# Reordering the attention loop on the tensor and vector engines: dense groups beside the probability transposes, and the probability split beside the next block's scores

A Trainium2 kernel in raw Bass, reviewed for correctness before it was run.

## The reference

~~~python
import jax, jax.numpy as jnp
from jax import lax
import numpy as np
D_MODEL = 1024
BATCH = 1
SEQ = 256
DEPTH = 1
DEC_BATCH = 1
DEC_SEQ = 1024
PAST_LEN = 128
N_ATT_HEADS = 16
N_KV_GROUPS = 4
ATT_HEAD_DIM = D_MODEL // N_ATT_HEADS
ATT_WIDTH = N_ATT_HEADS * ATT_HEAD_DIM
KV_WIDTH = N_KV_GROUPS * ATT_HEAD_DIM
WINDOW = 128
BLOCK = 128
N_MLSTM_HEADS = 4
MLSTM_WIDTH = D_MODEL
MLSTM_HEAD_DIM = MLSTM_WIDTH // N_MLSTM_HEADS
CHUNK = 128
FORGET_BIAS = 3.0
D_FF = 2816
CONV_WIDTH = 3
EPS = 1e-6
SPLIT_SIZES = (ATT_WIDTH, KV_WIDTH, KV_WIDTH,
               MLSTM_WIDTH, MLSTM_WIDTH, MLSTM_WIDTH, MLSTM_WIDTH,
               2 * N_MLSTM_HEADS, 2 * N_MLSTM_HEADS, 2 * D_MODEL)
IN_WIDTH = int(sum(SPLIT_SIZES))
SPLIT_POINTS = tuple(int(c) for c in np.cumsum(SPLIT_SIZES)[:-1])
kernel_name = "hybrid_bidir_mlstm_swa_encoder"
F32 = jnp.float32
def rmsnorm(x, w):
    xf = x.astype(F32)
    y = xf * lax.rsqrt(jnp.mean(xf * xf, axis=-1, keepdims=True) + EPS)
    return (y * w.astype(F32)).astype(x.dtype)
def alibi_slopes(n_heads):
    return 2.0 ** (-8.0 * jnp.arange(1, n_heads + 1, dtype=F32) / n_heads)
def windowed_gqa_attention(q, k, v, sink):
    B, S, H, hd = q.shape
    G = k.shape[2]
    R = H // G
    nb = S // BLOCK
    qb = q.reshape(B, nb, BLOCK, G, R, hd)
    def windows(t):
        tb = t.reshape(B, nb, BLOCK, G, hd)
        pad = jnp.zeros((B, 1, BLOCK, G, hd), t.dtype)
        tp = jnp.concatenate([pad, tb, pad], axis=1)
        return jnp.concatenate([tp[:, :-2], tp[:, 1:-1], tp[:, 2:]], axis=2)
    kw = windows(k)
    vw = windows(v)
    rel = (jnp.arange(3 * BLOCK)[None, :] - BLOCK) - jnp.arange(BLOCK)[:, None]
    in_window = jnp.abs(rel) <= WINDOW
    alibi = (-alibi_slopes(H)[:, None, None] * jnp.abs(rel).astype(F32)[None]).reshape(G, R, BLOCK, 3 * BLOCK)
    sink_g = sink.astype(F32).reshape(G, R)
    scale = hd ** -0.5
    def block_fn(args):
        j, qj, kj, vj = args
        kpos = j * BLOCK - BLOCK + jnp.arange(3 * BLOCK)
        valid = in_window & ((kpos >= 0) & (kpos < S))[None, :]
        s = jnp.einsum('bqgrd,bkgd->bgrqk', qj.astype(F32), kj.astype(F32)) * scale + alibi
        s = jnp.where(valid, s, -jnp.inf)
        sink_col = jnp.broadcast_to(sink_g[None, :, :, None, None], s.shape[:-1] + (1,))
        p = jax.nn.softmax(jnp.concatenate([s, sink_col], axis=-1), axis=-1)[..., :-1]
        o = jnp.einsum('bgrqk,bkgd->bqgrd', p, vj.astype(F32))
        return o.astype(qj.dtype)
    out = lax.map(block_fn, (jnp.arange(nb), jnp.moveaxis(qb, 1, 0),
                             jnp.moveaxis(kw, 1, 0), jnp.moveaxis(vw, 1, 0)))
    return jnp.moveaxis(out, 0, 1).reshape(B, S, H * hd)
def mlstm_chunkwise(q, k, v, log_i, log_f):
    B, H, S, dh = q.shape
    nc = S // CHUNK
    def to_chunks(t):
        return jnp.moveaxis(t.reshape((B, H, nc, CHUNK) + t.shape[3:]), 2, 0)
    lower = jnp.tril(jnp.ones((CHUNK, CHUNK), dtype=bool))
    def step(carry, xs):
        C, n, m = carry
        qc, kc, vc, li, lf = xs
        b = jnp.cumsum(lf, axis=-1)
        d = b[..., :, None] - b[..., None, :] + li[..., None, :]
        d = jnp.where(lower, d, -jnp.inf)
        m_inter = b + m[..., None]
        m_t = jnp.maximum(m_inter, jnp.max(d, axis=-1))
        w_inter = jnp.exp(m_inter - m_t)
        a = jnp.einsum('bhtd,bhsd->bhts', qc, kc) * jnp.exp(d - m_t[..., None])
        num = w_inter[..., None] * jnp.einsum('bhtd,bhde->bhte', qc, C) + jnp.einsum('bhts,bhse->bhte', a, vc)
        den = w_inter * jnp.einsum('bhtd,bhd->bht', qc, n) + jnp.sum(a, axis=-1)
        h = num / jnp.maximum(jnp.abs(den), jnp.exp(-m_t))[..., None]
        b_last = b[..., -1]
        g = b_last[..., None] - b + li
        m_new = jnp.maximum(b_last + m, jnp.max(g, axis=-1))
        decay = jnp.exp(b_last + m - m_new)
        wk = jnp.exp(g - m_new[..., None])[..., None] * kc
        C_new = decay[..., None, None] * C + jnp.einsum('bhsd,bhse->bhde', wk, vc)
        n_new = decay[..., None] * n + jnp.sum(wk, axis=-2)
        return (C_new, n_new, m_new), h
    init = (jnp.zeros((B, H, dh, dh), F32), jnp.zeros((B, H, dh), F32), jnp.zeros((B, H), F32))
    _, hs = lax.scan(step, init, (to_chunks(q), to_chunks(k), to_chunks(v),
                                  to_chunks(log_i), to_chunks(log_f)))
    return jnp.moveaxis(hs, 0, 2).reshape(B, H, S, dh)
def bidirectional_mlstm(mq, mk, mv, mo, mi, mf, norm_w):
    B, S, _ = mq.shape
    Hm, dh = N_MLSTM_HEADS, MLSTM_HEAD_DIM
    def heads(t):
        return jnp.transpose(t.astype(F32).reshape(B, S, Hm, dh), (0, 2, 1, 3))
    q = heads(mq)
    k = heads(mk) * (dh ** -0.5)
    v = heads(mv)
    li = jnp.transpose(mi.astype(F32).reshape(B, S, 2, Hm), (2, 0, 3, 1))
    lf = jax.nn.log_sigmoid(jnp.transpose(mf.astype(F32).reshape(B, S, 2, Hm), (2, 0, 3, 1)) + FORGET_BIAS)
    h_fwd = mlstm_chunkwise(q, k, v, li[0], lf[0])
    flip = lambda t: jnp.flip(t, axis=2)
    h_bwd = flip(mlstm_chunkwise(flip(q), flip(k), flip(v), jnp.flip(li[1], -1), jnp.flip(lf[1], -1)))
    h = jax.nn.sigmoid(heads(mo)) * (h_fwd + h_bwd)
    h = h * lax.rsqrt(jnp.mean(h * h, axis=-1, keepdims=True) + EPS)
    h = jnp.transpose(h, (0, 2, 1, 3)).reshape(B, S, Hm * dh) * norm_w.astype(F32)
    return h.astype(mq.dtype)
def centred_depthwise_conv(a, w, b):
    S = a.shape[1]
    half = CONV_WIDTH // 2
    ap = jnp.pad(a, ((0, 0), (half, half), (0, 0)))
    out = sum(ap[:, t:t + S] * w[t] for t in range(CONV_WIDTH))
    return out + b
def encoder_layer(x, pre_mix_norm, w_in, b_in, attn_sink, mlstm_norm, w_att_branch,
                  w_mlstm_branch, w_out, post_mix_norm, pre_ffn_norm, w_ffn_up,
                  ffn_conv_w, ffn_conv_b, w_ffn_down, post_ffn_norm):
    B, S, _ = x.shape
    h = rmsnorm(x, pre_mix_norm)
    z = h @ w_in + b_in
    aq, ak, av, mq, mk, mv, mo, mi, mf, gates = jnp.split(z, SPLIT_POINTS, axis=-1)
    ya = windowed_gqa_attention(aq.reshape(B, S, N_ATT_HEADS, ATT_HEAD_DIM),
                                ak.reshape(B, S, N_KV_GROUPS, ATT_HEAD_DIM),
                                av.reshape(B, S, N_KV_GROUPS, ATT_HEAD_DIM), attn_sink)
    ym = bidirectional_mlstm(mq, mk, mv, mo, mi, mf, mlstm_norm)
    g_att, g_mlstm = jnp.split(jax.nn.sigmoid(gates), 2, axis=-1)
    merged = g_att * (ya @ w_att_branch) + g_mlstm * (ym @ w_mlstm_branch)
    x = x + rmsnorm(merged @ w_out, post_mix_norm)
    h2 = rmsnorm(x, pre_ffn_norm)
    a, gate = jnp.split(h2 @ w_ffn_up, 2, axis=-1)
    a = centred_depthwise_conv(a, ffn_conv_w, ffn_conv_b)
    f = jax.nn.gelu(a, approximate=True) * gate
    x = x + rmsnorm(f @ w_ffn_down, post_ffn_norm)
    return x
def setup_inputs(seed: int = 0) -> dict:
    key = jax.random.key(seed)
    ks = jax.random.split(key, 20)
    nrm = lambda k, shape, s: jax.random.normal(k, shape, F32) * s
    gain = lambda k, n: 1.0 + nrm(k, (DEPTH, n), 0.05)
    return {
        "x_prompt": nrm(ks[0], (BATCH, SEQ, D_MODEL), 1.0),
        "x_sample": nrm(ks[1], (DEC_BATCH, DEC_SEQ, D_MODEL), 1.0),
        "pre_mix_norm": gain(ks[2], D_MODEL),
        "w_in": nrm(ks[3], (DEPTH, D_MODEL, IN_WIDTH), D_MODEL ** -0.5),
        "b_in": nrm(ks[4], (DEPTH, IN_WIDTH), 0.02),
        "attn_sink": nrm(ks[5], (DEPTH, N_ATT_HEADS), 0.5),
        "mlstm_norm": gain(ks[6], MLSTM_WIDTH),
        "w_att_branch": nrm(ks[7], (DEPTH, ATT_WIDTH, D_MODEL), ATT_WIDTH ** -0.5),
        "w_mlstm_branch": nrm(ks[8], (DEPTH, MLSTM_WIDTH, D_MODEL), MLSTM_WIDTH ** -0.5),
        "w_out": nrm(ks[9], (DEPTH, D_MODEL, D_MODEL), D_MODEL ** -0.5),
        "post_mix_norm": gain(ks[10], D_MODEL),
        "pre_ffn_norm": gain(ks[11], D_MODEL),
        "w_ffn_up": nrm(ks[12], (DEPTH, D_MODEL, 2 * D_FF), D_MODEL ** -0.5),
        "ffn_conv_w": nrm(ks[13], (DEPTH, CONV_WIDTH, D_FF), CONV_WIDTH ** -0.5),
        "ffn_conv_b": nrm(ks[14], (DEPTH, D_FF), 0.02),
        "w_ffn_down": nrm(ks[15], (DEPTH, D_FF, D_MODEL), D_FF ** -0.5),
        "post_ffn_norm": gain(ks[16], D_MODEL),
    }
def reference(x_prompt, x_sample, pre_mix_norm, w_in, b_in, attn_sink, mlstm_norm,
              w_att_branch, w_mlstm_branch, w_out, post_mix_norm, pre_ffn_norm,
              w_ffn_up, ffn_conv_w, ffn_conv_b, w_ffn_down, post_ffn_norm):
    def trunk(x):
        for l in range(DEPTH):
            x = encoder_layer(x, pre_mix_norm[l], w_in[l], b_in[l], attn_sink[l], mlstm_norm[l],
                              w_att_branch[l], w_mlstm_branch[l], w_out[l], post_mix_norm[l],
                              pre_ffn_norm[l], w_ffn_up[l], ffn_conv_w[l], ffn_conv_b[l],
                              w_ffn_down[l], post_ffn_norm[l])
        return x
    y_prompt = trunk(x_prompt)
    y_sample = trunk(x_sample)
    return (y_prompt, y_sample)
_drawn_inputs = setup_inputs
def setup_inputs(seed=0):
    import zlib
    import numpy as np
    out = dict(_drawn_inputs(seed))
    spreads = {}
    factors = {'attn_sink': 7.523, 'ffn_conv_b': 4.97}
    for name, (base, spread) in spreads.items():
        noise = np.random.default_rng([zlib.crc32(name.encode()), seed]).standard_normal(out[name].shape)
        drawn = base * np.exp(spread * noise) if base else spread * noise
        out[name] = __import__('jax').numpy.asarray(drawn.astype(out[name].dtype))
    for name, factor in factors.items():
        out[name] = (out[name] * factor).astype(out[name].dtype)
    return out
~~~

## The kernel before

This version passed the check below.

Parts that the change does not touch are left out, as marked.

~~~python
import numpy as np
import concourse.bass as bass
from concourse import mybir
F32 = mybir.dt.float32
F32R = mybir.dt.float32r
ALU = mybir.AluOpType
ACT = mybir.ActivationFunctionType
AX = mybir.AxisListType
P = 128
D = 1024
KT = D // P
SEQ_A, SEQ_B = 256, 1024
T = SEQ_A + SEQ_B
NB = T // P
NB_A = SEQ_A // P
HEADS = 4
DH = 256
HD = 64
QPG = 4
FF = 2816
FT = FF // P
EPS = 1e-6
FORGET_BIAS = 3.0
HALF = T // 2
WIN = HALF + 2
BIG = 1e30
C_MQ, C_MK, C_AQ, C_AKV, C_G, C_IF = 0, 8, 16, 24, 28, 44
C_PRE, C_MLN, C_POSTMIX, C_PREFFN, C_POSTFFN = 45, 53, 61, 69, 77
C_CW, C_CB = 85, 85 + 3 * FT
NCOL = C_CB + FT
M_UNITS, A_UNITS = 8, 7
U_B = 1 + HEADS * (M_UNITS + A_UNITS)
W_MB, W_OUT = U_B, U_B + 2 * KT
W_UP = W_OUT + KT
W_DOWN = W_UP + 2 * FT
B_MB, B_AB, B_OUT = 0, KT, (2 * KT, 3 * KT)
B_UP = (4 * KT, 7 * KT + 2 * FT)
B_DOWN = (B_UP[0] + 2 * FT, B_UP[1] + 2 * FT)
B_END = B_DOWN[1] + 3 * KT
S_AT = [3 * P * r for r in range(4)]
M_FIRST = [2, 3]
M_BESIDE = [[2 * j + 4, 2 * j + 5] for j in range(NB - 2)] + [[20], [21]]
TURN_BANK = [6, 7, 5]
CHUNKS = [(0, 512), (512, 1024), (1024, T)]
WCH = [(0, 322), (322, WIN)]
OCH = [(0, HALF // 2), (HALF // 2, HALF)]
ACH = [(0, 432), (432, 864), (864, T)]
POOL_ADDS = (1, 3, 5)
FZ = 14
# ... lines 50 to 70 left out
RING, RAW, LAST_GROUP = unit_tables()
# ... lines 72 to 93 left out
GROUPS, GROUP_COUNT = group_tables()
# ... lines 95 to 100 left out
def build(nc, w, xt, cols, bvo, sink, outs):
    zo = nc.dram_tensor("zo_scratch", (HEADS, NB, P, DH), F32).ap()
    gs = nc.dram_tensor("gate_scratch", (4 * HEADS, P, T), F32).ap()
    ya_d = nc.dram_tensor("ya_scratch", (D, T), F32).ap()
    ym_d = nc.dram_tensor("ym_scratch", (D, T), F32).ap()
    mb_d = nc.dram_tensor("mlstm_branch_scratch", (KT, P, T), F32).ap()
    h2_d = nc.dram_tensor("h2_scratch", (KT, P, WIN), F32).ap()
    yo_d = nc.dram_tensor("down_scratch", (KT, P, HALF), F32).ap()
    x1_d = nc.dram_tensor("x1_scratch", (2, KT, P, WIN), F32).ap()
    rows_d = nc.dram_tensor("rows_scratch", (5, 8, T), F32).ap()
    dec_d = nc.dram_tensor("decay_scratch", (8, NB), F32).ap()
# ... lines 112 to 154 left out
    HC_AQ, HC_AKV, HC_G, HC_MLN, HC_MQ, HC_MK = 20, 22, 23, 27, 30, 32
# ... lines 156 to 176 left out
    YA_AT = [0, 1, 2, 3, 4, 6, 7, 5]
# ... lines 178 to 199 left out
    ps = nc.alloc_psum_tensor("ps", [P, 8, 512], F32)
    def sem(name):
        return nc.alloc_semaphore(name)
# ... lines 203 to 337 left out
    with ctx_block as block:
# ... lines 339 to 702 left out
        def _(act):
# ... lines 704 to 752 left out
            def evac_a(g, h):
                a, b = CHUNKS[g % 3]
                u = g // 3
                if u < 4:
                    if g >= 2:
                        act.wait_ge(s_gs[g % 2], lin(lambda k: 16 * (6 * k + g // 2), h))
                    evac(lambda k: ("A", k, g), h, g_st[:, g % 2, 0:b - a],
                         hc[:, HC_G + u:HC_G + u + 1], -1.0, ACT.Exp).then_inc(ev_act, 1)
                elif u < 6:
                    evac(lambda k: ("A", k, g), h, aq_t[:, u - 4, a:b], hc[:, HC_AQ + u - 4:HC_AQ + u - 3]
                         ).then_inc(ev_act, 1)
# ... lines 764 to 850 left out
            def split_query(j, h):
                if j == 1:
                    act.wait_ge(s_ym, lin(lambda k: 160 * (k + 1), h))
                elif j > 1:
                    act.wait_ge(a_s_done, lin(lambda k: NB * k + j, h))
                for odd in range(2):
# ... lines 857 to 874 left out
            def attend(h, dense):
# ... lines 876 to 886 left out
                for j in range(NB):
# ... lines 888 to 896 left out
                    if not dense and j == 0:
                        ym_hi(2, 3, 4)
                    for g in M_BESIDE[j]:
                        if dense and g < 12:
                            evac_m(g, h, 1)
# ... lines 902 to 915 left out
        def _(dve):
            V = nc.vector
# ... lines 918 to 990 left out
            def evac_vo(blk, h, shift=0):
# ... lines 992 to 994 left out
                if blk >= 2:
                    dve.wait_ge(s_os[blk % 2], lin(lambda k: 16 * (5 * (k + shift) + blk // 2), h))
                elif shift:
                    dve.wait_ge(s_os[blk % 2], lin(lambda k: 16 * 5 * (k + shift), h))
                bank = (12 + blk) % 2
# ... lines 1000 to 1058 left out
                    V.scalar_tensor_tensor(small[:, 4:6], nd[:, :, DH], -1.0, nd[:, :, DH], ALU.mult, ALU.max)
                    dve.drain()
                    for d in range(2):
                        V.tensor_tensor(small[:, d:d + 1], small[:, 4 + d:5 + d], tcol(2, d, h, ch[d]), ALU.max)
                    dve.drain()
                    V.reciprocal(small[:, 2:4], small[:, 0:2])
                    dve.drain()
                    for d in range(2):
                        if i < 5:
                            V.tensor_scalar(h_acc[:, ch[d]], nd[:, d, 0:DH], small[:, 2 + d:3 + d], None, ALU.mult)
                        else:
                            V.scalar_tensor_tensor(h_acc[:, ch[d]], nd[:, d, 0:DH], small[:, 2 + d:3 + d],
                                                   h_acc[:, ch[d]], ALU.mult, ALU.add)
                    evac_gate(2 * i, h)
                    if i >= 5:
                        dve.wait_ge(m_ze, lin(lambda k: 5 * k + i - 4, h))
                        V.reciprocal(o_ld[:], o_ld[:])
                        dve.drain()
                        for d in range(2):
                            V.tensor_tensor(h_acc[:, ch[d]], h_acc[:, ch[d]], o_ld[:, d], ALU.mult)
                        dve.drain()
                        for d in range(2):
                            last = V.scalar_tensor_tensor(o_ld[:, d], h_acc[:, ch[d]], 1.0, h_acc[:, ch[d]],
                                                          ALU.mult, ALU.mult, accum_out=small[:, 6 + d:7 + d])
                        last.then_inc(m_ss, 1)
                    if i + 1 < NB:
                        dve.wait_ge(m_cu, lin(lambda k: 9 * k + i + 1, h))
                        for d in range(2):
                            if not updates(d, i):
                                continue
                            for dt in range(2):
                                src = ps[:, 3 + 2 * d + dt, 0:DH + 1]
                                if fresh(d, i):
                                    last = V.tensor_copy(c_st[:, d, dt], src)
                                else:
                                    last = V.scalar_tensor_tensor(
                                        c_st[:, d, dt], c_st[:, d, dt],
                                        decay[:, bass.ds(h * NB + (d * HEADS * NB + ch[d]), 1)], src,
                                        ALU.mult, ALU.add)
                        last.then_inc(m_c, 1)
            def scores_max(j, h):
                kb = kblocks(j)
                a, b = (kb[0] - j + 1) * P, (kb[-1] - j + 2) * P
                dve.wait_ge(a_s_done, lin(lambda k: NB * k + j + 1, h))
                flat = ps[:, 2:5, :].rearrange("p b t -> p (b t)")
                if j > 0:
                    dve.wait_ge(a_t, lin(lambda k: NB * k + j, h))
                for r in range(QPG):
                    V.scalar_tensor_tensor(prob[:, r, a:b], absrel[:, a:b], slope8[:, bass.ds(h * QPG + r, 1)],
                                           flat[:, S_AT[r] + a:S_AT[r] + b], ALU.mult, ALU.add)
                dve.drain()
                V.tensor_reduce(small[:, 16:20], prob[:, :, a:b], AX.X, ALU.max)
            def exp_bias(j, h):
                dve.drain()
                V.scalar_tensor_tensor(small[:, 16:20], sinks[:, bass.ds(h * QPG, QPG)], HD ** 0.5, small[:, 16:20],
                                       ALU.mult, ALU.max)
                dve.drain()
                V.tensor_scalar(small[:, 20:24], small[:, 16:20], -(HD ** -0.5), None, ALU.mult)
                dve.drain()
                V.tensor_tensor(small[:, 28:32], sinks[:, bass.ds(h * QPG, QPG)], small[:, 20:24],
                                ALU.add).then_inc(a_m, 1)
            def normalise(j, h):
                kb = kblocks(j)
                a, b = (kb[0] - j + 1) * P, (kb[-1] - j + 2) * P
                dve.wait_ge(a_x, lin(lambda k: NB * k + j + 1, h))
                V.tensor_tensor(small[:, 36:40], small[:, 32:36], small[:, 24:28], ALU.add)
                dve.drain()
                V.reciprocal(small[:, 36:40], small[:, 36:40])
                dve.drain()
                for r in range(QPG):
                    last = V.tensor_scalar(prob[:, r, a:b], prob[:, r, a:b], small[:, 36 + r:37 + r], None, ALU.mult)
                last.then_inc(a_p, 1)
            def next_columns(h):
                V.tensor_copy(hc[:, HC_MQ:HC_MQ + 2], colt[:, bass.ds(h * 2 + C_MQ, 2)])
                V.tensor_copy(hc[:, HC_MK:HC_MK + 2], colt[:, bass.ds(h * 2 + C_MK, 2)]).then_inc(a_sel, 1)
            def gate_product(n):
                dve.wait_ge(b_done, n + 1)
                dve.wait_ge(s_gw[n % 3], 16 * (n // 3 + 1))
                a, b = CHUNKS[n % 3]
                V.tensor_tensor(gw[:, a:b], gw[:, a:b], ps[:, n % 2, 0:b - a], ALU.mult).then_inc(b_mix, 1)
            def split_values(h):
                dve.wait_ge(a_avt, lin(lambda k: k + 1, h))
                for n, blocks in enumerate((6, NB - 6)):
                    src = ps[:, 5 + n, 0:blocks * HD].rearrange("p (c e) -> p c e", c=blocks)
                    V.tensor_scalar(v_hl[n][:, :, 0], src, 1.0, None, ALU.mult)
                    dve.drain()
                    last = V.tensor_tensor(v_hl[n][:, :, 1], src, v_hl[n][:, :, 0].bitcast(F32), ALU.subtract)
                last.then_inc(a_av, 1)
            def split_query(j, h):
                dve.wait_ge(a_qh, lin(lambda k: NB * k + j + 1, h))
                for odd in range(2):
                    rows, other = slice(HD * odd, HD * odd + HD), slice(HD - HD * odd, P - HD * odd)
                    last = V.tensor_tensor(q_st[j > 0][other, odd], aq_t[rows, :, j * P:(j + 1) * P],
                                           q_st[j > 0][rows, odd].bitcast(F32), ALU.subtract)
                last.then_inc(a_ql, 1)
            def split_probs(j, h):
                if j == 0:
                    for s in range(2):
                        dve.wait_ge(s_gs[s], lin(lambda k: 16 * 6 * (k + 1), h))
                for n in range(len(kblocks(j))):
                    dve.wait_ge(a_pt, lin(lambda k: tiles_before(NB) * k + tiles_before(j) + n + 1, h))
                    last = V.tensor_tensor(prob_l[:, n], ps[:, TURN_BANK[n], :], prob_h[:, n].bitcast(F32),
                                           ALU.subtract)
                last.then_inc(a_pl, 1)
            def add_out(j, h):
                dve.wait_ge(a_oc, lin(lambda k: NB * k + j + 1, h))
                V.tensor_tensor(ya_st[:], ya_st[:], ps[0:HD, 5, :].rearrange("p (r t) -> p r t", r=QPG),
                                ALU.add).then_inc(a_o, 1)
            def attend(h, dense):
                dve.drain()
                split_values(h)
                dve.wait_ge(a_kh, lin(lambda k: k + 1, h))
                V.tensor_tensor(kk_l[:], kk_t[:], kk_h[:].bitcast(F32), ALU.subtract).then_inc(a_kl, 1)
                split_query(0, h)
                dve.wait_ge(m_y, lin(lambda k: 5 * (k + 1), h))
                scores_max(0, h)
                exp_bias(0, h)
                split_query(1, h)
                normalise(0, h)
                for j in range(NB):
                    if j + 1 < NB:
                        scores_max(j + 1, h)
                        exp_bias(j + 1, h)
                    split_probs(j, h)
                    if j + 2 < NB:
                        split_query(j + 2, h)
                    vo = [g - 12 for g in M_BESIDE[j] if dense and g >= 12]
                    for blk in vo[:1]:
                        evac_vo(blk, h, 1)
                    if not dense and j == 1:
                        for k in range(KT - 2, KT):
                            dve.wait_ge(b_hi, k + 1)
                            V.tensor_tensor(yl[:, k], ym_raw[:, k], yh[:, k].bitcast(F32), ALU.subtract
                                            ).then_inc(b_mlod, 1)
                    if j + 1 < NB:
                        normalise(j + 1, h)
                    for blk in vo[1:]:
                        evac_vo(blk, h, 1)
                    if not dense and j >= 1:
                        gate_product(2 * j - 2)
                        gate_product(2 * j - 1)
                    add_out(j, h)
                if dense:
                    pick_rows(h + 1)
                if not dense:
                    for n in range(2 * NB - 2, 3 * KT):
                        gate_product(n)
                dve.wait_ge(s_ya, lin(lambda k: 16 * NB * (k + 1), h))
                dve.wait_ge(m_ye, lin(lambda k: 5 * (k + 1), h))
            pick_rows(0)
            with dve.Fori(0, HEADS - 1) as h:
                mlstm(h, True)
                attend(h, True)
            mlstm(HEADS - 1, False)
            attend(HEADS - 1, False)
            for k in range(KT):
                dve.wait_ge(b_hi, KT + k + 1)
                V.tensor_tensor(yl[:, k], ya_raw[:, YA_AT[k]], yh[:, k].bitcast(F32), ALU.subtract).then_inc(b_alo, 1)
            dve.drain()
            with dve.Fori(0, KT // 2) as i:
                for g in range(6):
                    s, (a, b) = g // 3, ACH[g % 3]
                    ga, mb = g_ld[:, g % 2, 0, 0:b - a], g_ld[:, g % 2, 1, 0:b - a]
                    dve.wait_ge(s_gl[g % 2], i * 96 + 32 * (g // 2 + 1))
                    dve.wait_ge(b_done, i * 6 + (3 * KT + g + 1))
                    V.tensor_tensor(ga, ga, ps[:, g, 0:b - a], ALU.mult)
                    dve.drain()
                    V.tensor_tensor(ga, ga, mb, ALU.add)
                    dve.drain()
                    hi = mg_h[:, bass.ds(i * 2 + s, 1), a:b].rearrange("p o t -> p (o t)")
                    lo = mg_l[:, bass.ds(i * 2 + s, 1), a:b].rearrange("p o t -> p (o t)")
                    V.tensor_scalar(hi, ga, 1.0, None, ALU.mult)
                    dve.drain()
                    V.tensor_tensor(lo, ga, hi.bitcast(F32), ALU.subtract)
                    dve.drain()
                    dve.sem_inc(b_ml, 1)
                    dve.sem_inc(b_mix, 1)
            dve.drain()
            V.memset(ones[:], 1.0)
            dve.drain()
            def add_squares(st, m, k):
                if k == 0:
                    return
                slots = 4 if st == 0 else 1
                for c, (a, b) in enumerate(WCH if st_width(st, m) == WIN else OCH):
                    j = 2 * k + c - 2
                    dve.wait_ge(q_sq[st], 16 * m + j + 3)
                    V.tensor_tensor(acc[st][:, a:b], acc[st][:, a:b], sq[st][:, j % slots, 0:b - a], ALU.add)
                    dve.drain()
                    dve.sem_inc(q_acc[st], 1)
            def residual(g, k):
                V.scalar_tensor_tensor(x1[g][:, k], x1[g][:, k], colt[:, C_POSTMIX + k:C_POSTMIX + k + 1], rs[:],
                                       ALU.mult, ALU.mult)
                dve.drain()
                V.tensor_tensor(x1[g][:, k], x1[g][:, k], xr[g][:, k], ALU.add).then_inc(n_x1, 1)
            def h2_value(g, k):
                V.scalar_tensor_tensor(xr[g][:, k], x1[g][:, k], colt[:, C_PREFFN + k:C_PREFFN + k + 1], rs[:],
                                       ALU.mult, ALU.mult).then_inc(n_h2, 1)
            def h2_lo(g, k):
                dve.wait_ge(n_hh, g * KT + k + 1)
                V.tensor_tensor(h2_l[:, k], h2_raw[:, k], h2_h[:, k].bitcast(F32), ALU.subtract).then_inc(n_hl, 1)
            for k in range(KT):
                add_squares(0, 0, k)
            dve.wait_ge(n_rs, 1)
            dve.wait_ge(s_xr, 16)
            for k in range(KT):
                residual(0, k)
                if k:
                    add_squares(0, 1, k - 1)
            add_squares(0, 1, KT - 1)
            dve.wait_ge(n_rs, 2)
            for k in range(KT):
                h2_value(0, k)
                if k:
                    h2_lo(0, k - 1)
            h2_lo(0, KT - 1)
            def up_tile(half, i, s, f_hi, f_lo):
                if half == 0:
                    segments = [(0, 256, 0), (256, HALF, 257)]
                else:
                    segments = [(0, HALF, 1)]
                dve.wait_ge(c_ae, i * 2 + (half * FT + s + 1))
                if isinstance(i, int):
                    col = lambda n: colt[:, 2 * i + C_CW + n * FT + s:2 * i + C_CW + n * FT + s + 1]
                else:
                    col = lambda n: colt[:, bass.ds(i * 2 + (C_CW + n * FT + s), 1)]
                for a, b, o in segments:
                    V.tensor_scalar(cv[:, a:b], a_s[:, o + 1:o + 1 + b - a], col(1), col(3), ALU.mult, ALU.add)
                dve.drain()
                for a, b, o in segments:
                    V.scalar_tensor_tensor(cv[:, a:b], a_s[:, o:o + b - a], col(0), cv[:, a:b], ALU.mult, ALU.add)
                dve.drain()
                for a, b, o in segments:
                    last = V.scalar_tensor_tensor(cv[:, a:b], a_s[:, o + 2:o + 2 + b - a], col(2), cv[:, a:b],
                                                  ALU.mult, ALU.add)
                last.then_inc(c_cv, 1)
                dve.wait_ge(c_ge, i * 2 + (half * FT + s + 1))
                dve.wait_ge(s_used, i * 4 + used(B_UP[half] + 2 * s + 1))
                for c, (a, b) in enumerate(OCH):
                    V.tensor_tensor(fs[:, a:b], fs[:, a:b], ps[:, 4 * s + 2 + c, 0:b - a], ALU.mult)
                dve.drain()
                V.tensor_scalar(f_hi, fs[:], 1.0, None, ALU.mult)
                dve.drain()
                V.tensor_tensor(f_lo, fs[:], f_hi.bitcast(F32), ALU.subtract).then_inc(c_fl, 1)
# ... lines 1303 to 1368 left out
        def _(pe):
# ... lines 1370 to 1398 left out
            def vo_group(blk, h, shift=0):
# ... lines 1400 to 1408 left out
                ins.then_inc(d_done, 1)
            def m_dense(g, h, shift=0):
                if g < 12:
                    unit_group("M", g // 3, g % 3, h, shift)
# ... lines 1413 to 1426 left out
            for g in range(22):
                m_dense(g, 0)
            pe.wait_ge(p_exp, 1)
            pe.wait_ge(s_cstp, 1)
# ... lines 1431 to 1462 left out
                pe.wait_ge(m_a, lin(lambda k: NB * k + i + 1, h))
                for d in range(2):
                    ins = mm(ps[:, 4 + 2 * d, 0:DH + 1], ex[:, d], v_tok[:, chunk_of(d, i)], start=True, stop=True)
                ins.then_inc(m_nd, 1)
            def m_update(i, h):
                if i + 1 == NB:
                    return
                pe.wait_ge(m_wk, lin(lambda k: NB * k + i + 1, h))
                pe.wait_ge(m_ndx, lin(lambda k: NB * k + i + 1, h))
                for d in range(2):
                    if updates(d, i):
                        for dt in range(2):
                            ins = mm(ps[:, 3 + 2 * d + dt, 0:DH + 1], wk[:, d, dt * P:(dt + 1) * P],
                                     v_tok[:, chunk_of(d, i)], start=True, stop=True)
                ins.then_inc(m_cu, 1)
            def m_turn(i, h):
                pe.wait_ge(m_yn, lin(lambda k: 5 * k + i - 4, h))
                if i + 1 < NB:
                    pe.wait_ge(m_wk, lin(lambda k: NB * k + i + 2, h))
                else:
                    pe.wait_ge(m_wk, lin(lambda k: NB * k + i + 1, h))
                for d in range(2):
                    for dt in range(2):
                        ins = nc.tensor.transpose(ps[:, 7, 256 * dt + P * d:256 * dt + P * d + P],
                                                  h_acc[:, chunk_of(d, i), dt * P:(dt + 1) * P], ident[:])
                ins.then_inc(m_y, 1)
            def turn_values(h):
                for c in range(NB):
                    bank, at_c = (5, c) if c < 6 else (6, c - 6)
                    ins = nc.tensor.transpose(ps[:, bank, at_c * HD:(at_c + 1) * HD],
                                              av_t[HD:P, c * P:(c + 1) * P], ident[HD:P, HD:P])
                ins.then_inc(a_avt, 1)
            def mlstm(h, is_dense):
                for i in range(NB):
                    m_scores(i, h)
                    unit_group("A", (2 * i) // 3, (2 * i) % 3, h)
                    m_numden(i, h)
                    if i > 5:
                        m_turn(i - 1, h)
                    unit_group("A", (2 * i + 1) // 3, (2 * i + 1) % 3, h)
                    m_update(i, h)
                unit_group("A", 6, 2, h)
                def before_values(k):
                    if k == KT - 1:
                        pe.wait_ge(m_ndx, lin(lambda k: NB * (k + 1), h))
                        pe.wait_ge(ev_act, lin(lambda k: GROUPS[("A", k, 20)][3], h))
                if is_dense:
                    unit_group("M", 0, 0, h, 1, before=before_values)
                else:
                    before_values(KT - 1)
                turn_values(h)
                m_turn(NB - 1, h)
            def a_scores(j, h):
                kb = kblocks(j)
                a, b = (kb[0] - j + 1) * P, (kb[-1] - j + 2) * P
                if j == 0:
                    pe.wait_ge(a_kl, lin(lambda k: k + 1, h))
                else:
                    pe.wait_ge(a_m, lin(lambda k: NB * k + j, h))
                pe.wait_ge(a_ql, lin(lambda k: NB * k + j + 1, h))
                for r in range(QPG):
                    lo = S_AT[r] + a
                    while lo < S_AT[r] + b:
                        hi = min(S_AT[r] + b, (lo // 512 + 1) * 512)
                        k0 = (j - 1) * P + lo - S_AT[r]
                        for n, keys in enumerate((kk_h, kk_l)):
                            ins = mm(ps[:, 2 + lo // 512, lo % 512:lo % 512 + hi - lo], q_st[j > 0][:, r % 2, r // 2],
                                     keys[:, k0:k0 + hi - lo], start=n == 0, stop=n == 1)
                        lo = hi
                ins.then_inc(a_s_done, 1)
            def a_turn(j, h):
                pe.wait_ge(a_p, lin(lambda k: NB * k + j + 1, h))
                if j == 0:
                    pe.wait_ge(a_av, lin(lambda k: k + 1, h))
                kb = kblocks(j)
                for n, blk in enumerate(kb):
                    o = (blk - j + 1) * P
                    if n == 2:
                        if j + 1 < NB:
                            a_scores(j + 1, h)
                        pe.wait_ge(a_o, lin(lambda k: NB * k + j, h))
                    for r in range(QPG):
                        ins = nc.tensor.transpose(ps[:, TURN_BANK[n], r * P:(r + 1) * P], prob[:, r, o:o + P], ident[:])
                ins.then_inc(a_t, 1)
                if len(kb) < 3 and j + 1 < NB:
                    a_scores(j + 1, h)
            def a_values(j, h):
                pe.wait_ge(a_pl, lin(lambda k: NB * k + j + 1, h))
                kb = kblocks(j)
                if len(kb) < 3 and j > 0:
                    pe.wait_ge(a_o, lin(lambda k: NB * k + j, h))
                for n, blk in enumerate(kb):
                    vals = v_block(blk).rearrange("p s e -> p (s e)")
                    mm(ps[:, 5, :], vals, prob_h[:, n], start=n == 0, stop=False)
                    ins = mm(ps[:, 5, :], vals, prob_l[:, n], start=False, stop=n == len(kb) - 1)
                ins.then_inc(a_v, 1)
            def branch_m(n):
                u, (a, b) = n // 3, CHUNKS[n % 3]
                if n == 0:
                    pe.wait_ge(ev_act, GROUP_COUNT["act"])
                if n % 3 == 0:
                    pe.wait_ge(s_split, U_B + B_MB + u + 1)
                if n >= 2:
                    pe.wait_ge(b_mix, n - 1)
                def ym_tile(k):
                    if k < KT - 2:
                        pe.wait_ge(b_mlo, k + 1)
                    else:
                        pe.wait_ge(b_mlod, k - KT + 3)
                dense(ps[:, n % 2, 0:b - a], u % 4, (lambda k: yh[:, k, a:b], lambda k: yl[:, k, a:b]),
                      before=ym_tile if n == 0 else None).then_inc(b_done, 1)
            def attend(h, is_dense):
                if is_dense:
                    m_dense(1, h, 1)
                pe.wait_ge(m_ye, lin(lambda k: 5 * (k + 1), h))
                a_scores(0, h)
                if is_dense:
                    for g in M_FIRST:
                        m_dense(g, h, 1)
                for j in range(NB):
                    a_turn(j, h)
                    if is_dense:
                        for g in M_BESIDE[j]:
                            m_dense(g, h, 1)
                    elif j >= 1:
                        branch_m(2 * j - 2)
                        branch_m(2 * j - 1)
                    a_values(j, h)
                if not is_dense:
                    for n in range(2 * NB - 2, 3 * KT):
                        branch_m(n)
                pe.wait_ge(a_o, lin(lambda k: NB * (k + 1), h))
            with pe.Fori(0, HEADS - 1) as h:
                mlstm(h, True)
                attend(h, True)
            mlstm(HEADS - 1, False)
            attend(HEADS - 1, False)
            pe.wait_ge(b_mix, 3 * KT)
            with pe.Fori(0, KT // 4) as i:
                for g in range(12):
                    u, (a, b) = g // 3, ACH[g % 3]
                    if g % 3 == 0:
                        pe.wait_ge(s_split, i * 4 + (U_B + B_AB + u + 1))
                    pe.wait_ge(b_mix, i * 12 + (3 * KT + g - 5))
                    before = (lambda k: pe.wait_ge(b_alo, k + 1)) if g == 0 else None
                    dense(ps[:, g % 6, 0:b - a], u, (lambda k: yh[:, k, a:b], lambda k: yl[:, k, a:b]),
                          before=before).then_inc(b_done, 1)
            def two_chunks(bank0, slot, hi, lo, chunks, **kw):
                for c, (a, b) in enumerate(chunks):
                    ins = dense(ps[:, bank0 + c, 0:b - a], slot, (lambda k: hi(k)[:, a:b], lambda k: lo(k)[:, a:b]),
                                **kw)
                return ins
            def feature_sum(st, m, bank):
                pe.wait_ge(q_acc[st], 14 * (m + 1))
                for c, (a, b) in enumerate(WCH if st_width(st, m) == WIN else OCH):
                    ins = mm(ps[:, bank + c, 0:b - a], ones[:], acc[st][:, a:b], start=True, stop=True)
                ins.then_inc(n_sum, 1)
            for g in range(2):
                for k in range(KT):
                    n = g * KT + k
                    before = None
                    if n == 0:
                        pe.wait_ge(b_ml, 3 * (KT - 1))
                        pe.wait_ge(b_mix, 6 * KT - 3)
                        before = lambda kk: pe.wait_ge(b_ml, 3 * KT) if kk == KT - 1 else None
                    if n >= 4:
                        pe.wait_ge(o_ev, n - 3)
                    pe.wait_ge(s_split, U_B + B_OUT[0] + n + 1)
                    t0 = g * (T - WIN)
                    two_chunks(2 * (k % 4), n % 4, lambda kk: mg_h[:, kk, t0:t0 + WIN],
                               lambda kk: mg_l[:, kk, t0:t0 + WIN], WCH, before=before).then_inc(s_used, 1)
                    if n == KT:
                        pe.wait_ge(o_ev, KT)
                        feature_sum(0, 0, 6)
                    if n == KT + 4:
                        pe.wait_ge(o_ev, KT + 4)
                        feature_sum(0, 1, 6)
                    if n in (KT + 2, KT + 6):
                        pe.wait_ge(n_rs, 1 if n == KT + 2 else 2)
            def up_tiles(half, lo, hi, sums, start=False):
                gate_ch = [(2 * half, 2 * half + 320), (2 * half + 320, 2 * half + 640)]
                with pe.Fori(lo // 2, hi // 2) as i:
                    for s in range(2):
                        pe.wait_ge(c_fl, i * 2 + (half * (FT + 2) + s + 1))
                        p = B_UP[half] + 2 * s
                        pe.wait_ge(s_split, i * 4 + (U_B + p + 1))
                        before = None
                        if start:
                            pe.wait_ge((o_ev, e_ev)[half], (2 - half) * KT - 2 + 2 * s)
                            before = (lambda k: pe.wait_ge(n_hl, KT * half + k + 1)) if s == 0 else None
                        two_chunks(4 * s, 2 * s, lambda k: h2_h[:, k], lambda k: h2_l[:, k], WCH,
                                   before=before).then_inc(s_used, 1)
                        pe.wait_ge(s_split, i * 4 + (U_B + p + 2))
                        pe.wait_ge(n_rs, sums)
                        two_chunks(4 * s + 2, 2 * s + 1, lambda k: h2_h[:, k], lambda k: h2_l[:, k], gate_ch
                                   ).then_inc(s_used, 1)
            for half in range(2):
                up_tiles(half, 0, 2, 2 + 2 * half, start=True)
                if half == 0:
                    up_tiles(half, 2, 4, 2)
                    pe.wait_ge(c_fl, 5)
                    feature_sum(1, 0, 2)
                    up_tiles(half, 4, 10, 3)
                    pe.wait_ge(c_fl, 11)
                    feature_sum(1, 1, 2)
                    up_tiles(half, 10, FT, 4)
                else:
                    pe.wait_ge(c_fl, FT + 5)
                    feature_sum(1, 2, 2)
                    up_tiles(half, 2, FT, 5)
                pe.wait_ge(c_fl, (FT + 2) * half + 2 + FT - 1)
                for k in range(KT):
                    if k >= 4:
                        pe.wait_ge(e_ev, half * KT + k - 3)
                    for part in range(3):
                        p = B_DOWN[half] + 3 * k + part
                        if k == 0 and part == 2:
                            pe.wait_ge(c_fl, (FT + 2) * (half + 1))
                        pe.wait_ge(s_split, U_B + p + 1)
                        two_chunks(2 * (k % 4), p % 4, lambda kk: f_tile(kk, 0), lambda kk: f_tile(kk, 1), OCH,
                                   kts=8 if part < 2 else FT - 16, k_first=8 * part, first=part == 0, last=part == 2
                                   ).then_inc(s_used, 1)
            pe.wait_ge(e_ev, 2 * KT)
            feature_sum(1, 3, 0)
def pack_units(w_in, w_att, w_mlstm, w_out, w_up, w_down):
    n_q, n_kv, n_m = D, HEADS * HD, D
    off_ak, off_av = n_q, n_q + n_kv
    off_mq = off_av + n_kv
    off_mk, off_mv, off_mo = off_mq + n_m, off_mq + 2 * n_m, off_mq + 3 * n_m
    off_if = off_mo + n_m
    off_g = off_if + 4 * HEADS
    def unit(wt, cols):
        return wt[:, cols].reshape(KT, P, P).transpose(1, 0, 2).reshape(P, KT * P)
    def sl(a):
        return slice(a, a + P)
    units = [unit(w_in, sl(off_if))]
    for h in range(HEADS):
        c = h * DH
        for o in (off_mq, off_mk, off_mo, off_mv):
            units += [unit(w_in, sl(o + c)), unit(w_in, sl(o + c + P))]
        for o in (off_g, off_g + D):
            units += [unit(w_in, sl(o + c)), unit(w_in, sl(o + c + P))]
        units += [unit(w_in, sl(c)), unit(w_in, sl(c + P))]
        kv = np.concatenate([w_in[:, off_ak + h * HD:off_ak + (h + 1) * HD],
                             w_in[:, off_av + h * HD:off_av + (h + 1) * HD]], axis=1)
        units.append(unit(kv, slice(0, P)))
# ... lines 1709 to 1740 left out
def kernel(x_prompt, x_sample, pre_mix_norm, w_in, b_in, attn_sink, mlstm_norm, w_att_branch, w_mlstm_branch,
# ... lines 1742 to 1759 left out
    args = [nc.dram_tensor(n, v.shape, mybir.dt.from_np(v.dtype), kind="ExternalInput").ap()
            for n, v in arrays.items()]
    out = nc.dram_tensor("yt", (KT, P, T), F32, kind="ExternalOutput").ap()
# ... lines 1763 to 1768 left out
~~~

## The change

The attention loop is rescheduled so that the tensor engine has dense work while it waits for a block's normalised probabilities. The first dense or branch group of each trip is issued ahead of `a_turn(j)`, and the second stays behind it. On the vector engine the low half of the split probabilities is formed before the next block's scores are taken up, so that `a_values(j)` can start sooner. The arithmetic and the semaphore totals stay the same.

~~~diff
--- before.py
+++ after.py
@@ -1175,12 +1175,12 @@
                 exp_bias(0, h)
                 split_query(1, h)
                 normalise(0, h)
                 for j in range(NB):
+                    split_probs(j, h)
                     if j + 1 < NB:
                         scores_max(j + 1, h)
                         exp_bias(j + 1, h)
-                    split_probs(j, h)
                     if j + 2 < NB:
                         split_query(j + 2, h)
                     vo = [g - 12 for g in M_BESIDE[j] if dense and g >= 12]
                     for blk in vo[:1]:
@@ -1579,14 +1579,17 @@
                 if is_dense:
                     for g in M_FIRST:
                         m_dense(g, h, 1)
                 for j in range(NB):
+                    if is_dense:
+                        m_dense(M_BESIDE[j][0], h, 1)
+                    elif j >= 1:
+                        branch_m(2 * j - 2)
                     a_turn(j, h)
                     if is_dense:
-                        for g in M_BESIDE[j]:
+                        for g in M_BESIDE[j][1:]:
                             m_dense(g, h, 1)
                     elif j >= 1:
-                        branch_m(2 * j - 2)
                         branch_m(2 * j - 1)
                     a_values(j, h)
                 if not is_dense:
                     for n in range(2 * NB - 2, 3 * KT):
~~~

## The check

The check is the build for the chip, then a run in the instruction-level simulator with its race detector on. The run must end, and the outputs must be finite and agree with the reference within bounds. The ways it can end:

A. it passes
B. a data race: two accesses to the same memory (SBUF, PSUM or DRAM) that nothing orders, a PSUM bank conflict among them
C. a semaphore race: a wait that different increments can meet, or an increment or clear that is not ordered with a wait and can change what the wait sees
D. deadlock or hang: instructions wait on each other for ever, whether the build finds the cycle, the simulator stops, or the run times out
E. NaN or inf turns up in an output or on the way
F. wrong values: finite, but they differ from the reference by more than the check allows
G. a read of memory that was never written or still holds another tile's data, or an access out of bounds
H. the build refuses the kernel: no space, an operand or instruction that the hardware rules do not allow, or a check of the builder such as low-precision accumulation
I. the chip stops the program with an error

## The review, before the run

The change moves existing calls only. No tile, shape, dtype, address or increment is new, so the risk lies in ordering and in wait cycles.

**PSUM banks 5, 6, 7 and `prob_l` (safe).** `split_probs(j)` now runs before `scores_max(j + 1)`, which used to wait on `a_t`. It still waits on `a_pt`, which has one increment per tile of block j. Those follow ACT's copies of the transposes, so they come after `a_t` of block j. PE issues those transposes after `a_values(j - 1)`, so the old readers of `prob_l` are finished. Bank 5 is rewritten by `a_values(j)` only after `a_pl`.

**`prob` (safe).** `scores_max(j + 1)` keeps its own waits on `a_s_done` and on `a_t`. Overwriting `prob` is still ordered after the transposes that read it.

**Banks 0 and 1, heads 0 to 2 (looks safe).** `m_dense(2j+4)` before `a_turn(j)` needs the evacuation of group 2j+2, which belongs to trip j-1. By then PE has issued all of trip j-1, including `a_scores(j)`. DVE and ACT can therefore finish trip j-1 without `a_turn(j)`. The order among dense groups is unchanged, so ring and evacuation counts stay aligned. ACT's order inside a trip is left out of the listing. If it took the exponentials of j+1 before the high copies of j, the new DVE order would also close a cycle here.

**Last head, `b_mix` (safe).** `branch_m(2j-2)` waits `b_mix >= 2j-3`. That is met by `gate_product(2j-4)` in DVE trip j-1, which does not need `a_turn(j)`.

**Last head, trip j = 1 (least trusted).** `branch_m(0)` is the only branch group with `before=ym_tile if n == 0`. For k = 6 and 7 it executes `pe.wait_ge(b_mlod, k - KT + 3)`, that is 1 and 2. The two visible increments of `b_mlod` match those two waits. They sit in DVE's own trip under `if not dense and j == 1:`, after `split_probs(1, h)`, `scores_max(2, h)`, `exp_bias(2, h)` and `split_query(3, h)`.

With h = 3 the numbers are these:
- `kblocks` gives 2 tiles for blocks 0, 1, 2 and 9 and 3 for the other six, so a head has 26 tiles.
- DVE enters trip 1 and waits in `split_probs(1)` for `a_pt >= 26*3 + 2 + 1 = 81`.
- ACT can make that increment only after the transposes of block 1, which means `a_t` reaching 32.
- Those transposes are in `a_turn(1)`. PE now reaches it only after `branch_m(0)`.
- `branch_m(0)` stops before its k = 6 matmuls, waiting for `b_mlod >= 1`.
- DVE would give that increment only after passing `split_probs(1)`.

The cycle is PE on `b_mlod`, DVE on `a_pt`, ACT on `a_t`, and back to PE. Nothing outside it can help, since `b_mlod` gets no earlier increment.

Putting `split_probs` back would not cure it. `scores_max(2)` waits `a_s_done >= 33` and `a_t >= 32`, and `a_turn(1)` supplies both. In the version before, `a_turn(1)` preceded `branch_m(0)`, so DVE reached the `b_mlod` block.

The Trainium skill's page "Debugging Trainium Hangs" lists an unsatisfiable set of semaphore waits first among causes of a kernel hang. This is one, and it does not depend on timing.

**Other points.** Values up to the stall are computed exactly as before, so numerics and uninitialised reads are not a concern. The build sees only legal instructions. A race reported earlier, in heads 0 to 2, is unlikely given the orderings above.

Chances: A 2%, B 2%, C 1%, D 93%, E 0%, F 1%, G 0%, H 1%, I 0%.

Forecast: D

## The result

The version deadlocked.

~~~text
DeadlockException: Deadlock detected!
simulate(): machine quiescent with 40 timeline(s) still parked — deadlock:
  core 0 I-10621: parked on DeviceAcquire { device: Engine { engine: PE, component: WAIT_STAGE }, role: OTHER, parts: DeviceParts { mask: 65535, mode: 0 } }
  core 0 I-10621: parked on SemWait { wait: SyncWait { sync_type: semaphore, id: 191, ant_name: Some("b_ym_lo_last_two"), wait_mode: sem_ge_imm, wait_value: Some(1), wait_reg: None }, receive_overhead_ns: 29 }
  core 0 I-10622: parked on DeviceAcquire { device: Engine { engine: PE, component: WAIT_STAGE }, role: OTHER, parts: DeviceParts { mask: 65535, mode: 0 } }
  core 0 I-10623: parked on DeviceAcquire { device: Engine { engine: PE, component: WAIT_STAGE }, role: OTHER, parts: DeviceParts { mask: 65535, mode: 0 } }
  core 0 I-10625: parked on DeviceAcquire { device: Engine { engine: PE, component: WAIT_STAGE }, role: OTHER, parts: DeviceParts { mask: 65535, mode: 0 } }
  core 0 I-10626: parked on DeviceAcquire { device: Engine { engine: PE, component: WAIT_STAGE }, role: OTHER, parts: DeviceParts { mask: 65535, mode: 0 } }
  core 0 I-10627: parked on DeviceAcquire { device: Engine { engine: PE, component: WAIT_STAGE }, role: OTHER, parts: DeviceParts { mask: 65535, mode: 0 } }
  core 0 I-10629: parked on DeviceAcquire { device: Engine { engine: PE, component: WAIT_STAGE }, role: OTHER, parts: DeviceParts { mask: 65535, mode: 0 } }
  core 0 I-10630: parked on DeviceAcquire { device: Engine { engine: PE, component: WAIT_STAGE }, role: OTHER, parts: DeviceParts { mask: 65535, mode: 0 } }
  core 0 I-1445: parked on SemWait { wait: SyncWait { sync_type: semaphore, id: 193, ant_name: Some("b_group_done"), wait_mode: sem_ge_reg, wait_value: None, wait_reg: Some("Pool_tmp_1442") }, receive_overhead_ns: 35 }
  core 0 I-1446: parked on DeviceAcquire { device: Engine { engine: Pool, component: WAIT_STAGE }, role
~~~

## The repair

A later version passed the same check. Against the failing version:

~~~diff
--- before.py
+++ after.py
@@ -1576,25 +1576,24 @@
                     m_dense(1, h, 1)
                 pe.wait_ge(m_ye, lin(lambda k: 5 * (k + 1), h))
                 a_scores(0, h)
                 if is_dense:
                     for g in M_FIRST:
                         m_dense(g, h, 1)
                 for j in range(NB):
                     if is_dense:
                         m_dense(M_BESIDE[j][0], h, 1)
-                    elif j >= 1:
-                        branch_m(2 * j - 2)
                     a_turn(j, h)
                     if is_dense:
                         for g in M_BESIDE[j][1:]:
                             m_dense(g, h, 1)
                     elif j >= 1:
+                        branch_m(2 * j - 2)
                         branch_m(2 * j - 1)
                     a_values(j, h)
                 if not is_dense:
                     for n in range(2 * NB - 2, 3 * KT):
                         branch_m(n)
                 pe.wait_ge(a_o, lin(lambda k: NB * (k + 1), h))
             with pe.Fori(0, HEADS - 1) as h:
                 mlstm(h, True)
                 attend(h, True)
~~~

## Which parts matter

Each of these was run through the same check:

- only the part of the repair at lines 1585 to 1586 (from `elif j >= 1:`) of the failing version: failed with a data race ("RaceCondition: Single-core race (core 0) / READ(ring_h_49) without proper synchronization with prior op WRITE(ring_h_49) which is Pool instruction #147, but this READ is only synchronized with Pool instructions through #146. / Prior Instruction I-1400 :  PL TensorTensor wait:S[dense_done]>=172 out=[dt.float32r@ring_h_49_set:[[4096, 128], [512, 8], [1, 128]]] in=[dt.float32@raw_51_set:[[2048, 128], [1, 1024]], dt.float32@colt_91_set+174:[[175, 128], [0, 8], [0, 128]]] op=AluOpType.mult ")
- only the part of the repair at lines 1592 to 1592 (from `branch_m(2 * j - 1)`) of the failing version: deadlocked, as before

## Why

**The fault.** In the last head the tensor engine waits for a vector-engine result that comes later in the code than work which itself needs the tensor engine's next step. The cause is the new call ahead of the transposes:

`elif j >= 1:` / `branch_m(2 * j - 2)` / `a_turn(j, h)`

**Code order on the tensor engine.** After `attend`'s trip 0 the failing version runs `branch_m(0)` and then `a_turn(1, h)`. `branch_m(0)` is the only branch group given `before=ym_tile if n == 0`. For k = 6 that hook executes `pe.wait_ge(b_mlod, k - KT + 3)`, which is a wait for 1.

**Code order on the vector engine.** The shown increments of `b_mlod` stand under `if not dense and j == 1:`. In that same trip they come after `split_probs(1, h)`, `scores_max(2, h)`, `exp_bias(2, h)` and `split_query(3, h)`.

**The cycle, with h = 3 and NB = 10.**
- `split_probs(1)` waits for `a_pt` at 26·3 + 2 + 0 + 1 = 81. It then reads the transposes of block 1 from PSUM. The line that raises `a_pt` is left out above.
- `scores_max(2)` waits for `a_s_done >= 33` and `a_t >= 32`. Both come from the tensor engine in `a_turn(1)`: the transposes end in `ins.then_inc(a_t, 1)`, and a block with two tiles then calls `a_scores(2)`.
- `a_turn(1)` stands behind `branch_m(0)`, which stands still at k = 6.

So the tensor engine waits for `b_mlod`, and the vector engine cannot pass `scores_max(2)` to give it. `scores_max(2)` alone closes the cycle from printed lines, with no need of the scalar engine's part.

The message agrees. I-10621 is parked on `b_ym_lo_last_two` with `sem_ge_imm` and `wait_value: Some(1)`, and the instructions behind it are parked on the tensor engine's wait stage. The Pool wait on `b_group_done` fits a victim, since the stalled group never completes; its register value is not printed.

In the version before the change, `a_turn(1)` preceded `branch_m(0)`. The vector engine could therefore reach the `b_mlod` block without the branch group having finished.

**The repair.** It deletes the early call (lines 1585 to 1586) and puts `branch_m(2 * j - 2)` back after `a_turn(j, h)` (line 1592). This restores the old order of the branch groups and the transposes, so it is a cure and does not merely silence the check.

The partial runs show how the two pieces divide:
- Adding only the later call left the early one in place and still deadlocked. That fits the early call being the fault.
- Deleting only the early call gave a data race on `ring_h_49` instead. Groups 0, 2, …, 16 are then never issued, and `pe.wait_ge(s_split, U_B + B_MB + u + 1)` is executed only when `n % 3 == 0`. `branch_m(1)` then runs without group 0's wait on the weight unit. That race is new damage from the lost groups and was not hidden in the failing version. The run stopped there, so it does not show how far the program would have gone.

**Lines with no part in it.** The passing version keeps the early `m_dense(M_BESIDE[j][0], h, 1)` for the dense heads and the earlier `split_probs(j, h)`. Undoing only the `split_probs` move should still deadlock, because `scores_max(2)` also precedes the increments (not run).

**Not settled.** The printed message is cut off and does not show where the vector and scalar engines were parked. By the printed lines the vector engine stops at `scores_max(2)` at the latest; it stops already at `split_probs(1)` if `a_pt` is raised only after block 1's transposes, which the left-out lines would show.

## On a chip

It would hang on a chip too, because the cycle is in program order and in semaphore waits and does not depend on timing. This rests on the code and on the Trainium skill's page "Debugging Trainium Hangs", which names unsatisfiable semaphore waits as a usual cause of a kernel-level hang; no run on a chip is shown.

## The review in hindsight

The review forecast D and named the right place. The deciding step was to single out the group that differs from the others: "`branch_m(0)` is the only branch group with `before=ym_tile if n == 0`". It then placed the `b_mlod` increments in the vector engine's own trip, behind calls that need `a_turn(1)`. The tool's wait value of 1 is the one it computed for k = 6.

Its remark that putting `split_probs` back would not help rests on visible lines and is the stronger form of the argument. The version of the cycle it put first passes through "ACT can make that increment only after the transposes of block 1", although the producer of `a_pt` is in lines left out. The cycle through `scores_max(2)` needs no such step and could have come first.

It judged the dense heads and the earlier `split_probs` safe, and the repaired version, which keeps both, passed.

## What to carry to other kernels

When a call is moved earlier on one engine, list every wait inside it, including hooks that run only for the first group. For each wait, find the increment on the other engine and ask whether any call ahead of that increment needs work that now stands behind the moved call. A loop in which most trips are safe can still deadlock in the one trip that carries an extra wait. When moving a call back, delete and re-insert it together: here deleting alone dropped the weight wait and gave a race, and re-inserting alone left the deadlock.
